# Hand-over of the normalised mixer output to the FFN: on-chip TensorE transposes into PSUM replace the blockwise Vector transpose and DRAM round trip, with the operand sums rescheduled around it

A Trainium2 kernel in Tile, reviewed for correctness before it was run.

## The reference

~~~python
import math
import jax, jax.numpy as jnp
from jax import lax
import numpy as np
D_MODEL = 1024
BATCH = 1
SEQ = 1024
DEPTH = 1
GRID_W = 64
CTX_LEN = 256
N_MIXERS = 2
M_HEADS = 4
M_DV = D_MODEL // M_HEADS
M_DK = M_DV // 2
M_CHUNK = 128
M_PROJ = 2 * M_HEADS * M_DK + 2 * M_HEADS * M_DV + 4 * M_HEADS
F_GROUPS = 8
F_GROUP_DIM = D_MODEL // F_GROUPS
FFN_DIM = 2816
CONV_W = 3
EPS = 1e-6
kernel_name = "hybrid_mlstm_fourier_dit_block"
def rmsnorm(x, g):
    x32 = x.astype(jnp.float32)
    y = x32 * lax.rsqrt(jnp.mean(x32 * x32, axis=-1, keepdims=True) + EPS)
    return (y * g.astype(jnp.float32)).astype(x.dtype)
def modulate(h, shift, scale):
    return h * (1 + scale[..., None, :]) + shift[..., None, :]
def _ctx_stream_needed(layer):
    return any(j % N_MIXERS == 0 for j in range(layer + 1, DEPTH))
def mlstm_project(h, w_in, b_in):
    B, T, _ = h.shape
    hk, hv = M_HEADS * M_DK, M_HEADS * M_DV
    p = h @ w_in + b_in
    q, k, v, o, gates = jnp.split(p, [hk, 2 * hk, 2 * hk + hv, 2 * hk + 2 * hv], axis=-1)
    def heads(t, d):
        return t.reshape(B, T, M_HEADS, d).transpose(0, 2, 1, 3).astype(jnp.float32)
    q = heads(q, M_DK)
    k = heads(k, M_DK) * (M_DK ** -0.5)
    v = heads(v, M_DV)
    g = gates.astype(jnp.float32).reshape(B, T, 4, M_HEADS).transpose(2, 0, 3, 1)
    fwd = (g[0], jax.nn.log_sigmoid(g[1]))
    bwd = (g[2], jax.nn.log_sigmoid(g[3]))
    return q, k, v, o, fwd, bwd
def mlstm_zero_state(B):
    return (jnp.zeros((B, M_HEADS, M_DK, M_DV), jnp.float32),
            jnp.zeros((B, M_HEADS, M_DK), jnp.float32),
            jnp.zeros((B, M_HEADS), jnp.float32))
def mlstm_chunk_scan(q, k, v, logi, logf, state0, with_outputs):
    B, H, T, _ = q.shape
    L = M_CHUNK
    nc = T // L
    def chunks(t):
        return jnp.moveaxis(t.reshape((B, H, nc, L) + t.shape[3:]), 2, 0)
    tri = jnp.tril(jnp.ones((L, L), dtype=bool))
    def step(carry, inp):
        C, n, m = carry
        qc, kc, vc, li, lf = inp
        b = jnp.cumsum(lf, axis=-1)
        bL = b[..., -1]
        g_s = bL[..., None] - b + li
        m_new = jnp.maximum(bL + m, jnp.max(g_s, axis=-1))
        a = jnp.exp(bL + m - m_new)
        ws = jnp.exp(g_s - m_new[..., None])
        C_new = a[..., None, None] * C + jnp.einsum('bhs,bhsd,bhse->bhde', ws, kc, vc)
        n_new = a[..., None] * n + jnp.einsum('bhs,bhsd->bhd', ws, kc)
        if not with_outputs:
            return (C_new, n_new, m_new), None
        dmat = jnp.where(tri, b[..., :, None] - b[..., None, :] + li[..., None, :], -jnp.inf)
        inter = b + m[..., None]
        m_t = jnp.maximum(inter, jnp.max(dmat, axis=-1))
        w_inter = jnp.exp(inter - m_t)
        s = jnp.einsum('bhtd,bhsd->bhts', qc, kc) * jnp.exp(dmat - m_t[..., None])
        num = w_inter[..., None] * jnp.einsum('bhtd,bhde->bhte', qc, C) + jnp.einsum('bhts,bhse->bhte', s, vc)
        den = w_inter * jnp.einsum('bhtd,bhd->bht', qc, n) + jnp.sum(s, axis=-1)
        h = num / jnp.maximum(jnp.abs(den), jnp.exp(-m_t))[..., None]
        return (C_new, n_new, m_new), h
    state, hs = lax.scan(step, state0, (chunks(q), chunks(k), chunks(v), chunks(logi), chunks(logf)))
    if with_outputs:
        hs = jnp.moveaxis(hs, 0, 2).reshape(B, H, T, M_DV)
    return hs, state
def mlstm_direction(q, k, v, gates, state0, reverse, with_outputs):
    logi, logf = gates
    if reverse:
        q, k, v = q[:, :, ::-1], k[:, :, ::-1], v[:, :, ::-1]
        logi, logf = logi[..., ::-1], logf[..., ::-1]
    h, state = mlstm_chunk_scan(q, k, v, logi, logf, state0, with_outputs)
    if reverse and with_outputs:
        h = h[:, :, ::-1]
    return h, state
def mlstm_readout(h, o, norm_g, w_out):
    B, H, T, _ = h.shape
    hn = h * lax.rsqrt(jnp.mean(h * h, axis=-1, keepdims=True) + EPS)
    hn = hn * norm_g.astype(jnp.float32).reshape(H, 1, M_DV)
    hn = hn.transpose(0, 2, 1, 3).reshape(B, T, H * M_DV)
    y = (hn * jax.nn.sigmoid(o.astype(jnp.float32))).astype(o.dtype)
    return y @ w_out
def mlstm_mixer(hx, hc, w_in, b_in, norm_g, w_out, ctx_outputs):
    B = hx.shape[0]
    s0 = mlstm_zero_state(B)
    qc, kc, vc, oc, gfc, gbc = mlstm_project(hc, w_in, b_in)
    hcf, st_f = mlstm_direction(qc, kc, vc, gfc, s0, False, ctx_outputs)
    hcb, st_b = mlstm_direction(qc, kc, vc, gbc, s0, True, ctx_outputs)
    qx, kx, vx, ox, gfx, gbx = mlstm_project(hx, w_in, b_in)
    hxf, _ = mlstm_direction(qx, kx, vx, gfx, st_f, False, True)
    hxb, _ = mlstm_direction(qx, kx, vx, gbx, st_b, True, True)
    yx = mlstm_readout(hxf + hxb, ox, norm_g, w_out)
    yc = mlstm_readout(hcf + hcb, oc, norm_g, w_out) if ctx_outputs else None
    return yx, yc
def fourier_mixer(h, w_out, b_out):
    B, T, D = h.shape
    hg = h.astype(jnp.float32).reshape(B, T, F_GROUPS, F_GROUP_DIM)
    y = jnp.real(jnp.fft.fft2(hg, axes=(1, 3), norm="ortho")).reshape(B, T, D).astype(h.dtype)
    return y @ w_out + b_out
def dwconv3(g, w, b, axis):
    n = g.shape[axis]
    pad = [(0, 0)] * g.ndim
    pad[axis] = (1, 1)
    gp = jnp.pad(g, pad)
    return (lax.slice_in_dim(gp, 0, n, axis=axis) * w[0]
            + lax.slice_in_dim(gp, 1, n + 1, axis=axis) * w[1]
            + lax.slice_in_dim(gp, 2, n + 2, axis=axis) * w[2] + b)
def conv_ffn(h, up_w, conv_w, conv_b, down_w, on_grid):
    u, g = jnp.split(h @ up_w, 2, axis=-1)
    if on_grid:
        B, T, F = g.shape
        rows = T // GRID_W
        g = dwconv3(g.reshape(B, rows, GRID_W, F), conv_w, conv_b, axis=2).reshape(B, T, F)
    else:
        g = dwconv3(g, conv_w, conv_b, axis=1)
    return (jax.nn.silu(g) * u) @ down_w
def setup_inputs(seed: int = 0) -> dict:
    key = jax.random.key(seed)
    ks = jax.random.split(key, 24)
    D, F = D_MODEL, FFN_DIM
    NA = (DEPTH + N_MIXERS - 1) // N_MIXERS
    NB = DEPTH // N_MIXERS
    nrm = jax.random.normal
    x = nrm(ks[0], (BATCH, SEQ, D), jnp.float32)
    c = nrm(ks[1], (BATCH, D), jnp.float32)
    ctx = nrm(ks[2], (BATCH, CTX_LEN, D), jnp.float32)
    c_ctx = nrm(ks[3], (D,), jnp.float32)
    ada_w = nrm(ks[4], (DEPTH, D, 6 * D), jnp.float32) * D ** -0.5
    ada_b = 0.02 * nrm(ks[5], (DEPTH, 6 * D), jnp.float32)
    pre_mix_g = 1.0 + 0.05 * nrm(ks[6], (DEPTH, D), jnp.float32)
    post_mix_g = 1.0 + 0.05 * nrm(ks[7], (DEPTH, D), jnp.float32)
    pre_ffn_g = 1.0 + 0.05 * nrm(ks[8], (DEPTH, D), jnp.float32)
    post_ffn_g = 1.0 + 0.05 * nrm(ks[9], (DEPTH, D), jnp.float32)
    ffn_up_w = nrm(ks[10], (DEPTH, D, 2 * F), jnp.float32) * D ** -0.5
    ffn_conv_w = nrm(ks[11], (DEPTH, CONV_W, F), jnp.float32) * CONV_W ** -0.5
    ffn_conv_b = 0.02 * nrm(ks[12], (DEPTH, F), jnp.float32)
    ffn_down_w = nrm(ks[13], (DEPTH, F, D), jnp.float32) * F ** -0.5
    m_in_w = nrm(ks[14], (NA, D, M_PROJ), jnp.float32) * D ** -0.5
    lin_b = 0.02 * nrm(ks[15], (NA, M_PROJ - 4 * M_HEADS), jnp.float32)
    f_base = jnp.linspace(3.0, 6.0, M_HEADS, dtype=jnp.float32)
    gn = 0.1 * nrm(ks[16], (NA, 4, M_HEADS), jnp.float32)
    gate_b = gn + jnp.stack([jnp.zeros_like(f_base), f_base, jnp.zeros_like(f_base), f_base])[None]
    m_in_b = jnp.concatenate([lin_b, gate_b.reshape(NA, 4 * M_HEADS)], axis=-1)
    m_norm_g = 1.0 + 0.05 * nrm(ks[17], (NA, M_HEADS * M_DV), jnp.float32)
    m_out_w = nrm(ks[18], (NA, M_HEADS * M_DV, D), jnp.float32) * (M_HEADS * M_DV) ** -0.5
    f_out_w = nrm(ks[19], (NB, D, D), jnp.float32) * D ** -0.5
    f_out_b = 0.02 * nrm(ks[20], (NB, D), jnp.float32)
    return {"x": x, "c": c, "ctx": ctx, "c_ctx": c_ctx,
            "ada_w": ada_w, "ada_b": ada_b,
            "pre_mix_g": pre_mix_g, "post_mix_g": post_mix_g,
            "pre_ffn_g": pre_ffn_g, "post_ffn_g": post_ffn_g,
            "ffn_up_w": ffn_up_w, "ffn_conv_w": ffn_conv_w, "ffn_conv_b": ffn_conv_b,
            "ffn_down_w": ffn_down_w,
            "m_in_w": m_in_w, "m_in_b": m_in_b, "m_norm_g": m_norm_g, "m_out_w": m_out_w,
            "f_out_w": f_out_w, "f_out_b": f_out_b}
def reference(x, c, ctx, c_ctx, ada_w, ada_b, pre_mix_g, post_mix_g, pre_ffn_g, post_ffn_g,
              ffn_up_w, ffn_conv_w, ffn_conv_b, ffn_down_w,
              m_in_w, m_in_b, m_norm_g, m_out_w, f_out_w, f_out_b):
    cx = jax.nn.silu(c)
    cc = jax.nn.silu(c_ctx)
    h_ctx = ctx
    for i in range(DEPTH):
        is_mlstm = (i % N_MIXERS) == 0
        j = i // N_MIXERS
        ctx_out = _ctx_stream_needed(i)
        sh1, sc1, g1, sh2, sc2, g2 = jnp.split(cx @ ada_w[i] + ada_b[i], 6, axis=-1)
        if is_mlstm or ctx_out:
            csh1, csc1, cg1, csh2, csc2, cg2 = jnp.split(cc @ ada_w[i] + ada_b[i], 6, axis=-1)
        hx = modulate(rmsnorm(x, pre_mix_g[i]), sh1, sc1)
        if is_mlstm:
            hc = modulate(rmsnorm(h_ctx, pre_mix_g[i]), csh1, csc1)
            yx, yc = mlstm_mixer(hx, hc, m_in_w[j], m_in_b[j], m_norm_g[j], m_out_w[j], ctx_out)
        else:
            yx = fourier_mixer(hx, f_out_w[j], f_out_b[j])
            if ctx_out:
                hc = modulate(rmsnorm(h_ctx, pre_mix_g[i]), csh1, csc1)
                yc = fourier_mixer(hc, f_out_w[j], f_out_b[j])
        x = x + g1[..., None, :] * rmsnorm(yx, post_mix_g[i])
        if ctx_out:
            h_ctx = h_ctx + cg1[..., None, :] * rmsnorm(yc, post_mix_g[i])
        hx = modulate(rmsnorm(x, pre_ffn_g[i]), sh2, sc2)
        yx = conv_ffn(hx, ffn_up_w[i], ffn_conv_w[i], ffn_conv_b[i], ffn_down_w[i], True)
        x = x + g2[..., None, :] * rmsnorm(yx, post_ffn_g[i])
        if ctx_out:
            hc = modulate(rmsnorm(h_ctx, pre_ffn_g[i]), csh2, csc2)
            yc = conv_ffn(hc, ffn_up_w[i], ffn_conv_w[i], ffn_conv_b[i], ffn_down_w[i], False)
            h_ctx = h_ctx + cg2[..., None, :] * rmsnorm(yc, post_ffn_g[i])
    return x
_drawn_inputs = setup_inputs
def setup_inputs(seed=0):
    import zlib
    import numpy as np
    out = dict(_drawn_inputs(seed))
    spreads = {}
    factors = {'ffn_conv_b': 7.751}
    for name, (base, spread) in spreads.items():
        noise = np.random.default_rng([zlib.crc32(name.encode()), seed]).standard_normal(out[name].shape)
        drawn = base * np.exp(spread * noise) if base else spread * noise
        out[name] = __import__('jax').numpy.asarray(drawn.astype(out[name].dtype))
    for name, factor in factors.items():
        out[name] = (out[name] * factor).astype(out[name].dtype)
    return out
~~~

## The kernel before

This version passed the check below.

Parts that the change does not touch are left out, as marked.

~~~python
from contextlib import ExitStack
import concourse.bass as bass
import concourse.tile as tile
from concourse import bass_utils, mybir
from concourse.masks import make_identity
from concourse._compat import with_exitstack
F32 = mybir.dt.float32
F32R = mybir.dt.float32r
AF = mybir.ActivationFunctionType
ALU = mybir.AluOpType
P = 128
D = 1024
T = 1024
TC = 256
H = 4
DK = 128
DV = 256
VA = DV + 2
F = 2816
KT = D // P
NF = F // P
NCH = T // P
NJ = NCH + 2
GW = 64
EPS = 1e-6
NEG = -1.0e30
U_Q, U_K, U_O = 0, 4, 8
U_OUT = 16
U_UP = U_OUT + 8
U_DN = U_UP + 2 * NF
C_ADAB = 0
C_QB, C_KB, C_OB = 48, 52, 56
C_NG = 64
C_PREMIX, C_POSTMIX, C_PREFFN, C_POSTFFN = 72, 80, 88, 96
C_CW = 104
C_CB = C_CW + 3 * NF
N_COLS = C_CB + NF
NP = NF // 2
NPRE = 10
@with_exitstack
def kernel_body(
    ctx: ExitStack,
    tc: tile.TileContext,
    x_perm: bass.AP,
# ... lines 45 to 56 left out
):
    nc = tc.nc
    pe, act, dve, pool = nc.tensor, nc.scalar, nc.vector, nc.gpsimd
    const = ctx.enter_context(tc.tile_pool(name="const", bufs=1))
    wraw = ctx.enter_context(tc.tile_pool(name="wraw", bufs=3))
    whl = ctx.enter_context(tc.tile_pool(name="whl", bufs=3))
    psum = ctx.enter_context(tc.tile_pool(name="psum", bufs=1, space=bass.MemoryType.PSUM))
    dram = ctx.enter_context(tc.tile_pool(name="dram", bufs=1, space=bass.MemoryType.DRAM))
    PS = psum.tile([P, 8, 512], F32, name="PS")
    N_SPARE = 2304
    mixer, prologue, left = ExitStack(), ExitStack(), ExitStack()
    def right(stack, name):
        return stack.enter_context(tc.tile_pool(name=name, bufs=1, side="right", reuse_waits="tile"))
    SPARE = right(mixer, "spare").tile([P, N_SPARE], F32, name="SPARE")
    lpool = left.enter_context(tc.tile_pool(name="lpool", bufs=1, side="left", reuse_waits="tile"))
    pro = right(prologue, "pro")
    A11 = pro.tile([P, 4, 2, 512], F32R, name="A11p")
    A12 = pro.tile([P, 4, 2, 512], F32R, name="A12p")
    DUMP = pro.tile([P, 1024], F32, name="DUMP")
    XS = pro.tile([P, 4, 1024], F32, name="XS", tag="xtc")
    W = pro.tile([P, 6224], F32, name="W")
    early = ExitStack()
    epool = early.enter_context(tc.tile_pool(name="epool", bufs=1, side="left", reuse_waits="tile"))
    EARLY = lpool.tile([P, 4, 1024], F32, name="EARLY", tag="ctx")
    O_CR = 4416
    def a(off, n):
        return W[:, off:off + n]
    ident = const.tile([P, P], F32, name="ident")
    make_identity(nc, ident)
    ones = const.tile([P, 1], F32, name="ones")
    dve.memset(ones, 1.0)
    mhalf = const.tile([P, 4], F32, name="mhalf")
    dve.memset(mhalf, -0.5)
    cols = const.tile([P, N_COLS], F32, name="cols")
    accs = const.tile([P, 44], F32, name="accs")
# ... lines 92 to 97 left out
    mask = const.tile([P, 2, P], F32, name="mask")
# ... lines 99 to 103 left out
    KS = DK ** -0.5
    dcol = const.tile([P, 8], F32, name="dcol")
# ... lines 106 to 109 left out
    A1 = const.tile([P, 2, KT], F32, name="A1")
    B1 = const.tile([P, 2, KT], F32, name="B1")
    A2 = const.tile([P, KT], F32, name="A2")
    B2 = const.tile([P, KT], F32, name="B2")
    G12 = const.tile([P, 2, KT], F32, name="G12")
    st = const.tile([P, 48], F32, name="st")
    hsp = dram.tile([2, D, 512], F32, name="hsp")
    osp = dram.tile([KT, 2, P, 512], F32, name="osp")
    x1sp = dram.tile([2, 4, P, D], F32, name="x1sp")
    x2sp = dram.tile([2, D, 512], F32, name="x2sp")
    asp = dram.tile([7 * NP, P, 512], F32, name="asp")
    bsp = dram.tile([2, NP, P, 1024], F32, name="bsp")
    esp = dram.tile([NPRE, P, 1024], F32, name="esp")
    mwsp = dram.tile([P, 2 * P], F32, name="mwsp")
    psp = dram.tile([8, P, 512], F32, name="psp")
    pvsp = dram.tile([2, P, 4, 272], F32, name="pvsp")
    qsp = dram.tile([H, P, 512], F32, name="qsp")
    ksp = dram.tile([H, P, 256], F32, name="ksp")
    vsp = dram.tile([H, NJ, P, DV], F32, name="vsp")
    def next_raw(n=1024):
        return wraw.tile([P, 1088], F32, name="raw")[:, :n]
# ... lines 131 to 134 left out
    def unit(src, n=1024, eng=dve):
        raw = load_raw(src, n)
        hi = whl.tile([P, 1024], F32R, name="whi")
        lo = whl.tile([P, 1024], F32R, name="wlo")
# ... lines 139 to 144 left out
    def mm3(o, lhs, rhs, first, last, skip=False):
        (lh, ll), (rh, rl) = lhs, rhs
        pe.matmul(o, lh, rh, start=first, stop=False, skip_group_check=skip)
        pe.matmul(o, lh, rl, start=False, stop=False, skip_group_check=skip)
        pe.matmul(o, ll, rh, start=False, stop=last, skip_group_check=skip)
    def mm3w(o, lhs, rhs, first, last, skip=False):
        (lh, ll), (rh, rl) = lhs, rhs
        pe.matmul(o, lh, rh, start=first, stop=False, skip_group_check=skip)
        pe.matmul(o, ll, rh, start=False, stop=False, skip_group_check=skip)
        pe.matmul(o, lh, rl, start=False, stop=last, skip_group_check=skip)
    def product(bank, wp, xo, more=False, each=lambda: None):
        for kk in range(4):
            mm3(PS[:, bank], (wp[0][:, kk * P:(kk + 1) * P], wp[1][:, kk * P:(kk + 1) * P]),
                (xo[:, kk, 0], xo[:, kk, 1]), kk == 0 and not more, kk == 3, skip=more)
            each()
# ... lines 160 to 177 left out
    def prepare_gradually(n):
        load_ahead(state["part"] + n)
        for _ in range(n):
# ... lines 181 to 183 left out
            hi = whl.tile([P, 1024], F32R, name="whi")
            lo = whl.tile([P, 1024], F32R, name="wlo")
# ... lines 186 to 196 left out
    def plain(idx):
        def prepare(raw):
            hi = whl.tile([P, 1024], F32R, name="whi")
            lo = whl.tile([P, 1024], F32R, name="wlo")
# ... lines 201 to 203 left out
    def wunit(srcs):
        hi = whl.tile([P, 1024], F32R, name="whi")
        lo = whl.tile([P, 1024], F32R, name="wlo")
# ... lines 207 to 212 left out
    manual = ExitStack()
    manual.enter_context(tc.manual_schedule(engines={mybir.EngineType.PE}))
    def vsub(p_, i, j, s):
        return (wva, wvb)[p_][i, j, s]
    NV = (272, 256)
# ... lines 218 to 221 left out
    def v_plain(p_, i, j, prelude=False):
# ... lines 223 to 230 left out
        def unit_of(s):
            def prepare(_):
                hi = whl.tile([P, 1024], F32R, name="whi")
                lo = whl.tile([P, 1024], F32R, name="wlo")
# ... lines 235 to 237 left out
        def both(_):
            hi = whl.tile([P, 1024], F32R, name="whi")
            lo = whl.tile([P, 1024], F32R, name="wlo")
# ... lines 241 to 253 left out
    def k_plain(idx):
        def prepare(raw):
            hi = whl.tile([P, 1024], F32R, name="whi")
            lo = whl.tile([P, 1024], F32R, name="wlo")
# ... lines 258 to 261 left out
    QK, V = [], []
    VB = {}
# ... lines 264 to 270 left out
    def v_block(p_, name, s):
        n = 2 * NV[p_]
        def prepare(_):
# ... lines 274 to 279 left out
            hi = whl.tile([P, 1024], F32R, name="whi")
            lo = whl.tile([P, 1024], F32R, name="wlo")
# ... lines 282 to 285 left out
    def pair_group(idx1, idx2, t2=None):
        first = not pair0
        blk = pair0 if first else {}
        def load(raws=None):
            r1, r2 = raws or (next_raw(), next_raw())
            nc.sync.dma_start(r2, w[idx2])
            nc.sync.dma_start(r1, w[idx1])
            blk.update(b11=r1[:, :512], b21=r1[:, 512:], b12=r2[:, :512], b22=r2[:, 512:])
        def sums(i):
            b11, b21, b12, b22 = [blk[n] for n in ("b11", "b21", "b12", "b22")]
            d, x0, x1 = ((b11, b12, b11), (b12, b22, b12), (blk["t2"], b22, b11), (b21, b21, blk["t2"]))[i]
            pool.tensor_tensor(d, x0, x1, op=ALU.subtract)
        def w67(_):
            if not first:
                blk["t2"] = t2() if t2 else blk["b22"]
                for i in range(4):
                    sums(i)
            return wunit([blk["t2"], blk["b12"]])
        if first:
            blk.update(load=load, sums=sums, b22=None, t2=None)
        end = len(items) + 2
        items.append((None if first else load, lambda _: wunit([blk["b22"]]), 0 if first else 2, end))
# ... lines 308 to 318 left out
    V_ORDER = ("t2", "t3", "t1", "b22", "t4")
    PAIRS = [("q", h) for h in range(H)] + [("o", ft) for ft in range(0, KT, 2)]
# ... lines 321 to 339 left out
    RS = a(0, T + TC)
    RING = [a(1280 + i * 512, 512) for i in range(4)]
    VBC = [a(3328 + i * 272, 272) for i in range(4)]
    def rstd_of(dst, ssum, n, width=1):
        dve.tensor_scalar(dst, ssum, 1.0 / n, EPS, op0=ALU.mult, op1=ALU.add)
        pool.tensor_tensor(dst, dst, mhalf[:, :width], op=ALU.pow)
    def stat(i, src):
        xs = load_raw(src)
        act.activation(xs, xs, AF.Square, accum_out=st[:, i:i + 1])
        rstd_of(st[:, i:i + 1], st[:, i:i + 1], D)
    def stat_rows(s0, n, bank, keep=True):
        for i in range(n):
            pe.matmul(PS[:, bank + i // 4, i % 4 * P:(i % 4 + 1) * P],
                      st[:, s0 + i:s0 + i + 1].broadcast_to([P, P]), ident, start=True, stop=True)
        if keep:
            keep_rows(s0, n, bank)
    def keep_rows(s0, n, bank):
        for i in range(0, n, 4):
            m = min(4, n - i) * P
            act.copy(RS[:, (s0 + i) * P:(s0 + i) * P + m], PS[:, bank + i // 4, :m])
    AW = [pool_.tile([P, n, 1024], F32, name=f"AW{tag}", tag=tag)
          for pool_, n, tag in ((epool, 4, "quarter0"), (epool, 4, "quarter1"), (lpool, 8, "half1"))]
    ada_slots = [t[:, i] for t, n in zip(AW, (4, 4, 8)) for i in range(n)]
    def ada_dot(raw, which, dst, dest):
        dve.scalar_tensor_tensor(dest, raw, 1.0, sil[which], op0=ALU.mult, op1=ALU.mult, accum_out=dst)
    def ada_mix(kt, which):
        s, t = accs[:, 2 * which:2 * which + 1], accs[:, 2 * which + 1:2 * which + 2]
        for i, dst in ((2 * kt, s), (2 * kt + 1, t)):
            if which == 0:
                nc.sync.dma_start(ada_slots[i], ada[i])
            ada_dot(ada_slots[i], which, dst, DUMP)
        ada_put(kt, which)
    def ada_put(kt, which):
# ... lines 373 to 383 left out
    def norm_bias(xt, kt, which):
        act.activation(xt, xt, AF.Identity, bias=B1[:, which, kt:kt + 1])
    def first_half(kt):
        return (A11, A12)[kt // 4][:, kt % 4]
    squares = RS[:, 512:1024]
    startup = ExitStack()
    startup.enter_context(tc.manual_schedule(engines={mybir.EngineType.DVE, mybir.EngineType.Activation, mybir.EngineType.Pool}))
    for kt in range(1, KT):
        nc.sync.dma_start(XS8[:, kt], xT_in[kt, :, 0:512])
# ... lines 393 to 424 left out
    warm(5)
    def put_first(m, dst, bias):
        act.activation(dst, PS[:, m], AF.Identity, bias=bias)
    oi = [0]
# ... lines 429 to 456 left out
    for kt in range(KT):
# ... lines 458 to 470 left out
        if kt == KT - 1:
            for i in range(2):
                stat(8 + i, ctx_in[i * P:(i + 1) * P, :])
            XT2 = epool.tile([P, KT, 512], F32, name="XT2", tag="quarter0")
# ... lines 475 to 498 left out
    for m in range(8):
        t = EARLY[:, m // 2, (m % 2) * 512:(m % 2 + 1) * 512]
        if m < 4:
            put_first(m, t, first_bias(m))
            nc.sync.dma_start(qsp[m], t)
            if m == 3:
                CX = lpool.tile([P, KT, 256], F32, name="CX", tag="half1")
# ... lines 506 to 510 left out
    GT = const.tile([P, NJ, 16], F32, name="GT")
    cr_i = [0]
    def cr(n):
        cr_i[0] += 1
        o = O_CR + (cr_i[0] % 7) * 258
        return a(o, n)
    def v_product(bank, p_, xo, more=False, step=lambda q: None, done=lambda q: None):
        n = NV[p_]
        for s in range(2):
# ... lines 520 to 529 left out
    XTC, OPS = [], {}
    def make_ctx(kt):
        def f2():
            if not XTC:
                XTC.append(epool.tile([P, KT, 2, 256], F32R, name="XTC", tag="quarter1"))
# ... lines 535 to 538 left out
        return [(0, lambda: norm_scale(CX[:, kt], kt, 1, 1024, 256)), (0.8, f2), (1.6, f3)]
    def put(name, k, src, eng):
        split(OPS[name][:, k, 0], OPS[name][:, k, 1], src, eng)
    def make_ops(k):
# ... lines 543 to 551 left out
        def g5():
            if not OPS:
                t = lpool.tile([P, 2, 4, 2, 512], F32R, name="XB", tag="half1")
                OPS.update(S2=t[:, 0], S3=t[:, 1])
                OPS["S4"] = lpool.tile([P, 4, 2, 512], F32R, name="XC", tag="ctx")
# ... lines 557 to 570 left out
    def late_ops():
        OPS["S1"] = epool.tile([P, 4, 2, 512], F32R, name="XA", tag="quarter1")
        for k in range(4):
            put("S1", k, XT2[:, k], dve)
        OPS["A22"] = epool.tile([P, 4, 2, 512], F32R, name="XD", tag="quarter0")
# ... lines 576 to 581 left out
    N_V, T_V, T_C = 32, 0.69, 1.35
# ... lines 583 to 661 left out
    QK += [qkv.tile([P, 4608], F32, name=f"QK{i}") for i in range(2)]
    VF = [qkv.tile([P, 5160], F32, name=f"V{i}") for i in range(2)]
# ... lines 664 to 674 left out
    ADA = {4: 4, 5: 4, ("v", 0): 8, 6: 3, ("v", 1): 6, 7: 7}
# ... lines 676 to 693 left out
    u_t = const.tile([P, P], F32, name="u_t")
    ws_t = const.tile([P, P], F32, name="ws_t")
    fl_t = const.tile([P, P], F32, name="fl_t")
    a_t = const.tile([P, P], F32, name="a_t")
# ... lines 698 to 769 left out
    def v_areas(p_):
        n = NV[p_]
        U, Z = [QK[0][:, o:o + 1088].rearrange("p (q n) -> p q n", q=4)[:, :, :n] for o in (0, 1088)]
# ... lines 773 to 779 left out
    def v_pair(p_, slots):
        n = NV[p_]
        U, Z, vd, vb = v_areas(p_)
        va, vb_ = v_ap(2 * p_), v_ap(2 * p_ + 1)
        def each(bank, dst, base, m=n):
            for q in range(4):
                with tc.high_priority(60):
# ... lines 787 to 815 left out
    def tile_pair(m, slots, step=lambda: None, tail=None):
# ... lines 817 to 822 left out
        U, Z = area[:, 512 * par:512 * par + 512], area[:, 1024:1536]
# ... lines 824 to 876 left out
    hss = const.tile([P, H, NCH], F32, name="hss")
    MB = {}
    n_kp = [0] * H
    def key(h, d, j):
        z, second = h % 2, h > 1
        KP, KF = MB["KP"][z], MB["KF"][z]
# ... lines 883 to 907 left out
    def state_sum(h, d, j, ck):
        c, kp = ck
        pe.matmul(bank_d(h, d), kp, v_ap(h)[:, c, :257], start=True, stop=True)
    def state_step(h, d, j, src, dst):
        col = 64 * d + 10 * h + j
        if src is None:
# ... lines 914 to 948 left out
    def unit_(h, i):
        z, k0 = h % 2, 8 * (h // 2)
        CF, ES, HB, HTB = MB["CF"][z], MB["ES"][h // 2][z], MB["HB"][h // 2][z], MB["HT"][h // 2][z]
        B_T, B_N = 4 * z, 4 * z + 1
        Sp = PS[:, B_T:B_T + 1, P:2 * P]
        HT = HTB.rearrange("p (b c r) -> p b c r", b=8, c=4)
        t = [bc(h, i // 2, d) for d in range(2)]
        slots = (i % 2, 1 - i % 2)
        E = ES[:, (i % 2) * 256:][:, :256].rearrange("p (d t) -> p d t", d=2)
# ... lines 958 to 1009 left out
    YT, HS = [], []
# ... lines 1011 to 1026 left out
    def y_hi(half, f2, es=(0, 1)):
        for e in es:
            ft = 2 * f2 + e
            act.activation(yT(half, ft, 0), hn_sg(half, f2)[0][:, e], AF.Copy, scale=ng(ft))
    def y_lo(half, f2, es=(0, 1)):
        for e in es:
# ... lines 1033 to 1039 left out
    BW = [backward(h) for h in range(2)]
    def halves(t):
        return [t[:, 0:512], t[:, 512:1024]]
    def begin_scan():
        t = lpool.tile([P, 8192], F32, name="SA1", tag="half1")
        for n, o, size in (("KF", 0, 1024), ("CB", 1024, NCH * VA), ("CF", 3088, 2 * VA), ("KP", 3604, 384)):
            MB[n] = [t[:, z * 3988 + o:][:, :size] for z in range(2)]
        t = lpool.tile([P, 4096], F32, name="HBT", tag="ctx")
# ... lines 1048 to 1078 left out
    assert not rest
    manual.close()
    manual.enter_context(tc.manual_schedule(engines={getattr(mybir.EngineType, e) for e in ("PE", "Activation", "DVE", "Pool")}))
    early.close()
    hpool = left.enter_context(tc.tile_pool(name="hpool", bufs=1, side="left", reuse_waits="tile"))
    SA0 = hpool.tile([P, 8192], F32, name="SA0", tag="half0")
# ... lines 1085 to 1095 left out
    N = len(seq)
# ... lines 1097 to 1112 left out
    def y_tiles():
        YT.append(hpool.tile([P, KT, 2, 512], F32R, name="YT0", tag="half0"))
        HS.append(lpool.tile([P, 2, 2, 2, 512], F32, name="HS", tag="ctx"))
# ... lines 1116 to 1148 left out
    for u in range(N + 8):
# ... lines 1150 to 1185 left out
        for f, args in beside[u]:
            f(*args)
    manual.close()
    y_step(0, 2)
    y_step(0, 3)
    YT.append(lpool.tile([P, KT, 2, 512], F32R, name="YT1", tag="half1"))
    mixer.close()
    fpool = ctx.enter_context(tc.tile_pool(name="fpool", bufs=1, side="right", reuse_waits="tile"))
    def operand(pool_, i):
        return pool_.tile([P, 4, 2, 512], F32R, name=f"xa{i}", tag=f"xa{i}")
    A11, A12 = operand(fpool, 0), operand(fpool, 1)
    AR = fpool.tile([P, 12800], F32, name="AR")
    XL = AR[:, 0:4096].rearrange("p (q d) -> p q d", q=4)
    YB = AR[:, 4096:6144].rearrange("p (q d) -> p q d", q=4)
    GR = AR[:, 8192:9216]
    ss_m = const.tile([P, 8], F32, name="ss_m")
    rs2 = const.tile([P, NCH], F32, name="rs2")
    ctx.enter_context(tc.manual_schedule(engines={mybir.EngineType.PE}))
    for f in range(NPRE):
        plain(U_UP + 2 * f)
    TW = [AR[:, 8192 + i * 512:8704 + i * 512] for i in range(4)]
    def group(f):
        blk = {}
        def load():
            rg, ru = load_raw(w[U_UP + 2 * f]), load_raw(w[U_UP + 2 * f + 1])
            blk.update(b11=rg[:, :512], b21=rg[:, 512:], b12=ru[:, :512], b22=ru[:, 512:])
        def first(names):
            def prepare(_):
# ... lines 1214 to 1217 left out
                pool.tensor_tensor(t4, blk["b21"], t2, op=ALU.subtract)
                blk.update(t1=t1, t2=t2, t3=t3, t4=t4)
                return wunit([blk[n] for n in names])
            return prepare
        def more(names):
            return lambda _: wunit([blk[n] for n in names])
        names = [["t2", "t3"], ["t1", "t4"]] if f < NPRE else [["b11", "t2"], ["t3", "t1"], ["b21", "t4"]]
        end = len(items) + len(names)
        items.append((load, first(names[0]), 2, end))
# ... lines 1227 to 1230 left out
    DOWN = [("w", 0, 0), ("t", 1, 1), ("w", 1, 0), ("t", 0, 0), ("w", 1, 1), ("t", 0, 1), ("t", 1, 0)]
# ... lines 1232 to 1244 left out
    N_DU = (7 * NP + 1) // 2
    for u in range(N_DU):
        down_unit(u)
    def g_row(g):
        for c in range(2):
            for j in range(4):
                ct = 4 * c + j
                pe.matmul(PS[:, 4 + c, j * P:(j + 1) * P], G12[:, g, ct:ct + 1].broadcast_to([P, P]), ident,
                          start=True, stop=True)
            act.copy(GR[:, c * 512:(c + 1) * 512], PS[:, 4 + c])
    def scr(q):
        o = 9216 + 512 * (q % 2)
        return AR[:, o:o + 512]
    def first_half(q):
        act.activation(scr(q), PS[:, q], AF.Square, accum_out=ss_m[:, q:q + 1])
        dve.tensor_scalar(ss_m[:, q:q + 1], ss_m[:, q:q + 1], D * EPS, None, op0=ALU.add)
        dve.tensor_tensor(YB[:, q], PS[:, q], GR[:, :512], op=ALU.mult)
    def out_gemm(nk, lhs, plan, tail=0):
        nu = nk // 2
        def block(un, k0, q, ch):
# ... lines 1265 to 1269 left out
        for ch in range(2):
            tl = tail if ch else 0
            for u in range(nu - tl):
                un = take()
                for q in range(4):
                    block(un, 2 * u, q, ch)
                for g in plan.get(n, ()):
                    g()
                n += 1
            if tl:
                uns = [take(ahead=2 - t) for t in range(tl)]
                for q in range(4):
                    for t, un in enumerate(uns):
                        block(un, 2 * (nu - tl + t), q, ch)
                    for g in plan.get(n, ()):
                        g()
                    n += 1
    def post_norm(q):
        xl = XL[:, q]
        s = ss_m[:, 4 + q:5 + q]
        def f1():
            act.activation(scr(q), PS[:, 4 + q], AF.Square, accum_out=s)
            dve.tensor_scalar(s, s, ss_m[:, q:q + 1], 1.0 / D, op0=ALU.add, op1=ALU.mult)
            pool.tensor_tensor(s, s, mhalf[:, 0:1], op=ALU.pow)
        def f2():
            dve.scalar_tensor_tensor(scr(q), PS[:, 4 + q], s, GR[:, 512:], op0=ALU.mult, op1=ALU.mult)
            dve.scalar_tensor_tensor(xl[:, :512], YB[:, q], s, xl[:, :512], op0=ALU.mult, op1=ALU.add)
            pool.tensor_tensor(xl[:, 512:], scr(q), xl[:, 512:], op=ALU.add)
        return [f1, f2]
    def diagonal(finish):
        stages = [finish(q) for q in range(4)]
        n = len(stages[0])
        return [[stages[d - i][i] for i in (4, 1, 0, 2, 3) if i < n and 0 <= d - i < 4] for d in range(n + 3)]
    area = {}
    def mixer_finish(half):
        def finish(q):
            i = half * 4 + q
            r = rs2[:, i:i + 1]
            def xn():
                return HS[0][:, q % 2].rearrange("p a b t -> p (a b t)")[:, :1024]
            def f3():
                act.activation(xn(), XL[:, q], AF.Square, accum_out=r)
                rstd_of(r, r, D)
            def f4():
                act.activation(xn(), XL[:, q], AF.Copy, scale=r)
            def f5():
                TS = area["TS"].rearrange("p (b q r) -> p b q r", b=32, q=4)
                dve.transpose(TS[:, :, q], xn())
                nc.sync.dma_start(x1sp[half, q], XL[:, q])
                if q == 3:
                    for e in range(2):
                        dst = x2sp[half, e * 512:(e + 1) * 512].rearrange("(b f) (c t) -> c f b t", f=32, c=4)
                        for c in range(4):
                            act.dma_start(dst[c], TS[c * 32:(c + 1) * 32, 16 * e:16 * (e + 1)]
                                              .rearrange("p b q r -> p b (q r)"))
            return post_norm(q) + [f3, f4, f5]
        return finish
    def affine2(t, kt):
        act.activation(t, t, AF.Identity, scale=A2[:, kt:kt + 1], bias=B2[:, kt:kt + 1])
    A11X = AR[:, 6144:8192].rearrange("p (k t) -> p k t", k=4)
    A12X = AR[:, 10240:12288].rearrange("p (k t) -> p k t", k=4)
    A21X = AR[:, 4096:6144].rearrange("p (k t) -> p k t", k=4)
    A22X = A12X
    def load_x2(t, half, e):
        nc.sync.dma_start(t, x2sp[half, e * 512:(e + 1) * 512].rearrange("(k p) t -> p k t", p=P))
    def put(o, kk, src, eng=dve):
        split(o[:, kk, 0], o[:, kk, 1], src, eng)
    def make_first(kk, e):
        t = (A11X, A12X)[e][:, kk]
        affine2(t, kk + 4 * e)
        put((A11, A12)[e], kk, t)
    load_ahead(3)
    g_row(0)
    def firsts(q0):
        return [lambda q=q: first_half(q) for q in range(q0, q0 + 2)]
    HS.append([AR[:, o:o + 2048].rearrange("p (a e t) -> p a e t", a=2, e=2) for o in (6144, 10240)])
    for f2 in range(2):
        y_load(1, f2)
    def y_next(f2):
# ... lines 1349 to 1351 left out
    def load_x(half, q):
        return lambda: nc.sync.dma_start(XL[:, q], x_perm[half, q])
    plan = {u: [lambda u=u: y_next(u)] for u in range(4)}
    for q in range(4):
        plan[2 + q // 2].append(load_x(0, q))
    dg = diagonal(mixer_finish(0))
    plan.update({4: firsts(0), 5: firsts(2)})
    for q in range(4):
        plan[6 + q] = dg[q]
    out_gemm(KT, lambda k, lo: yT(0, k, lo), plan, tail=2)
    area["TS"] = hpool.tile([P, 4096], F32, name="TS", tag="half0")
    plan = {0: dg[4] + dg[5], 1: dg[6] + dg[7], 2: [lambda: load_x2(A11X, 0, 0), lambda: load_x2(A12X, 0, 1)]}
    dg = diagonal(mixer_finish(1))
    plan[3] = [load_x(1, q) for q in range(4)]
    plan[4] = firsts(0) + firsts(2)
    mf = [lambda kk=kk, e=e: make_first(kk, e) for e in range(2) for kk in range(4)]
    plan[5] = mf[:3]
    for q in range(4):
        plan[6 + q] = dg[q] + mf[3 + 2 * q:5 + 2 * q]
    out_gemm(KT, lambda k, lo: yT(1, k, lo), plan, tail=2)
    def conv(f, src, dst):
        cw = [cols[:, C_CW + t * NF + f:C_CW + t * NF + f + 1] for t in range(3)]
        act.activation(dst, src, AF.Identity, scale=cw[1], bias=cols[:, C_CB + f:C_CB + f + 1])
        g3 = src.rearrange("p (r t) -> p r t", t=GW)
        c3 = dst.rearrange("p (r t) -> p r t", t=GW)
        dve.scalar_tensor_tensor(c3[:, :, 1:], g3[:, :, :GW - 1], cw[0], c3[:, :, 1:], op0=ALU.mult, op1=ALU.add)
        dve.scalar_tensor_tensor(c3[:, :, :GW - 1], g3[:, :, 1:], cw[2], c3[:, :, :GW - 1], op0=ALU.mult, op1=ALU.add)
        act.activation(dst, dst, AF.Silu)
    def early(f):
        o = 1024 * (f % 4 if f > 1 else 10 + f)
        return AR[:, o:o + 512], AR[:, o + 512:o + 1024], AR[:, o:o + 1024]
    XO = {}
    def sum_steps():
        def s3(kk):
            affine2(A21X[:, kk], kk)
            dve.tensor_tensor(A11X[:, kk], A11X[:, kk], A21X[:, kk], op=ALU.subtract)
            put(XO["S3"], kk, A11X[:, kk])
        def s1(kk):
            dve.tensor_tensor(A21X[:, kk], A21X[:, kk], A22X[:, kk], op=ALU.add)
            put(XO["S1"], kk, A21X[:, kk], pool)
        def s2(kk):
            affine2(A22X[:, kk], kk + 4)
            dve.tensor_tensor(A11X[:, kk], A22X[:, kk], A11X[:, kk], op=ALU.subtract)
            put(XO["S2"], kk, A11X[:, kk])
        def s22(kk):
            put(XO["A22"], kk, A22X[:, kk], pool)
        def s4(kk):
            t = A21X[:, kk]
            affine2(t, kk + 4)
            dve.tensor_tensor(t, t, A11X[:, kk], op=ALU.subtract)
            put(XO["S4"], kk, t)
        return [[lambda g=g, kk=kk: g(kk) for kk in range(4)] for g in (s3, s2, s1, s22, s4)]
    def keep(f):
        nc.sync.dma_start(esp[f], early(f)[2])
    def run(*groups):
        for g in groups:
            for x in g:
                x()
    prev = None
    for f in range(NPRE):
        wp = take(ahead=1)
        product(f % 4, wp[0], A11)
        if f == 0:
            run(dg[4], dg[5])
        with tc.high_priority(60):
            act.copy(early(f)[0], PS[:, f % 4])
        if f == 1:
            run(dg[6])
        elif f == 2:
            left.close()
            apool = ctx.enter_context(tc.tile_pool(name="apool", bufs=1, side="left", reuse_waits="tile"))
            A22, S1, S2, S3, S4 = [operand(apool, i) for i in range(2, 7)]
            XO.update(A22=A22, S1=S1, S2=S2, S3=S3, S4=S4)
            sums = sum_steps()
            load_x2(A21X, 1, 0)
        elif f == NPRE - 3:
            run(sums[0][:2])
        elif f == NPRE - 2:
            run(sums[1][:2])
        elif f == NPRE - 1:
            run(sums[2][:2])
        if f:
            product((f - 1) % 4, prev[1], A12, more=True)
            conv(f - 1, PS[:, (f - 1) % 4], early(f - 1)[1])
        if f == 1:
            run(dg[7])
        elif f == NPRE - 3:
            run(sums[0][2:])
        elif f == NPRE - 2:
            run(sums[1][2:])
        elif f == NPRE - 1:
            run(sums[2][2:])
            load_x2(A21X, 0, 1)
        if f:
            keep(f - 1)
        if f == 2:
            load_x2(A22X, 1, 1)
        prev = wp
    f = NPRE - 1
    product(f % 4, prev[1], A12, more=True)
    conv(f, PS[:, f % 4], early(f)[1])
    keep(f)
    run(sums[3])
    wk_u3, wk_u2, _, _, wk_c1 = [AR[:, i * 512:512 + i * 512] for i in range(5)]
    aTs = []
    ring = [(0, 0), (1, 4), (1, 5), (1, 3), (0, 1)]
    a_slots = [6144, 7168, 10240, 11264]
    N_A = 7 * NP
    def aT(m, lo):
        return aTs[m // 4][:, m % 4, lo]
    def a_stage(j):
        o = a_slots[j % 4]
        return AR[:, o:o + 1024].rearrange("p (e t) -> p e t", e=2)
    def a_load(j):
        n = min(2, N_A - 2 * j)
        if n > 0:
            nc.sync.dma_start(a_stage(j)[:, :n], asp[2 * j:2 * j + n].rearrange("e p t -> p e t"))
    def a_split(j):
        if 2 * j >= N_A:
            return
        if j % 2 == 0:
            r, i = ring[j // 2 % 5]
            aTs.append(operand((fpool, apool)[r], i))
        t = a_stage(j)
        for e in range(min(2, N_A - 2 * j)):
# ... lines 1477 to 1479 left out
    def a_pair(f, j):
        if f == NF - 1:
            a_split(j)
            a_split(j + 1)
    EV0, EV1, OD0, OD1 = [AR[:, 4096 + i * 512:4608 + i * 512] for i in range(4)]
    SS = [AR[:, 10240 + i * 512:10752 + i * 512] for i in range(4)]
    TB = [[AR[:, o:o + 512] for o in os] for os in ((6144, 6656, 7168, 7680), (1024, 1536, 2560, 12288))]
# ... lines 1487 to 1498 left out
    def s_sums(i):
        s1, s2, s3, s4 = SS
        dve.tensor_tensor(s1, EV1, OD1, op=ALU.add)
        dve.tensor_tensor(s3, EV0, EV1, op=ALU.subtract)
        dve.tensor_tensor(s2, s1, EV0, op=ALU.subtract)
        dve.tensor_tensor(s4, OD0, s2, op=ALU.subtract)
        for p_, t in ((P2, OD0), (P4, OD1), (P5, s1), (P7, s3), (P6, s2), (P3, s4)):
            nc.sync.dma_start(asp[p_ * NP + i], t)
    T_0 = NPRE
    for f in range(NF):
        b = 4 * (f % 2)
# ... lines 1510 to 1514 left out
        if f == NF - 1:
            for j in range(4):
                a_load(j)
        e0 = 6144 + 1024 * (f % 2) if 0 < f < NPRE else 3072
        wk_p1, wk_c0 = AR[:, e0:e0 + 512], AR[:, e0 + 512:e0 + 1024]
        if f < NPRE:
            nc.sync.dma_start(AR[:, e0:e0 + 1024], esp[f])
            w6, w7 = take()
        else:
# ... lines 1524 to 1526 left out
            a_pair(f, 0)
        product(b + 1, w6, S2)
        dve.tensor_tensor(wk_u2, PS[:, b + 1], wk_p1, op=ALU.add)
        a_pair(f, 2)
        if f >= NPRE:
            w7, w5 = take()
        product(b + 2, w7, S3)
        dve.tensor_tensor(wk_u3, PS[:, b + 2], wk_u2, op=ALU.add)
        a_pair(f, 4)
        if f < NPRE:
            w5, w4 = take()
        product(b + 3, w5, S1)
        dve.tensor_tensor(u1, PS[:, b + 3], wk_u3, op=ALU.add)
        a_pair(f, 6)
        if f == 0:
            run(sums[4])
        if f >= NPRE:
            w2, w4 = take()
            product(b, w2, A12, more=True)
            conv(f, PS[:, b], wk_c0)
            a_pair(f, 8)
        product(b + 2, w4, A22, more=True)
        dve.tensor_tensor(g1, PS[:, b + 2], wk_u2, op=ALU.add)
        if T_0 <= f < T_0 + NP:
            t_sums(f - T_0)
        w3, = take()
        product(b + 3, w3, S4, more=True)
        conv(f, g1, wk_c1)
        dve.tensor_tensor(u0, PS[:, b + 3], wk_u2, op=ALU.add)
# ... lines 1556 to 1561 left out
    def load_x1(half, q):
        def f():
            for k in range(4):
                nc.sync.dma_start(XL[k * 32:(k + 1) * 32, q], x1sp[half, k, q * 32:(q + 1) * 32])
        return f
    for j in range(10, 14):
        a_load(j)
    UU = apool.tile([P, 8, 512], F32, name="UU", tag="xa6")
    CC = apool.tile([P, 8, 512], F32, name="CC", tag="xa2")
    U2 = [UU[:, q] for q in range(4)]
    U5 = [UU[:, 4 + q] for q in range(4)]
    CL = slice(0, 512), slice(512, 1024)
    def known(q, src, c):
        act.activation(scr(q), src, AF.Square, accum_out=ss_m[:, q:q + 1])
        dve.tensor_scalar(ss_m[:, q:q + 1], ss_m[:, q:q + 1], D * EPS, None, op0=ALU.add)
        dve.tensor_tensor(YB[:, q], src, GR[:, CL[c]], op=ALU.mult)
    def down_finish(half):
        c = 1 - half
        base = (U5, U2)[half]
        def finish(q):
            i = half * 4 + q
            xl, cc, s = XL[:, q], CC[:, q], ss_m[:, 4 + q:5 + q]
            def f0():
                dve.tensor_tensor(cc, PS[:, q], base[q], op=ALU.add)
            def f1():
                act.activation(scr(q), cc, AF.Square, accum_out=s)
                dve.tensor_tensor(CC[:, 4 + q], cc, GR[:, CL[c]], op=ALU.mult)
                dve.tensor_scalar(s, s, ss_m[:, q:q + 1], 1.0 / D, op0=ALU.add, op1=ALU.mult)
# ... lines 1590 to 1600 left out
    def v2(q):
        dve.tensor_tensor(CC[:, q], PS[:, 4 + q], U5[q], op=ALU.add)
        dve.tensor_tensor(U2[q], PS[:, 4 + q], U2[q], op=ALU.add)
        known(q, CC[:, q], 1)
    plan = {u: [] for u in range(N_DU + 6)}
    plan[1].append(lambda: g_row(1))
    plan[5] += each(lambda q: act.copy(U2[q], PS[:, q]))
    plan[10] += each(lambda q: dve.tensor_tensor(U2[q], PS[:, 4 + q], U2[q], op=ALU.add))
    plan[16] += each(lambda q: known(q, PS[:, q], 0))
    plan[21] += each(lambda q: dve.tensor_tensor(U5[q], PS[:, 4 + q], U2[q], op=ALU.add))
    for i, g in enumerate(diagonal(down_finish(0))):
        plan[27 + i] += g
    plan[32] += each(v2)
    for q in range(4):
        plan[18 + q].append(load_x1(0, q))
        plan[33 + (q > 1)].append(load_x1(1, q))
    TAIL = 3
    dg = diagonal(down_finish(1))
    for q in range(4):
        plan[N_DU - TAIL + q] += dg[q]
    def down_block(m, q, un):
        p_, i = divmod(m, NP)
        bank = 4 * (p_ % 2) + q
        mm3(PS[:, bank], (aT(m, 0)[:, q * P:(q + 1) * P], aT(m, 1)[:, q * P:(q + 1) * P]), un,
            i == 0 and p_ != P2, i == NP - 1, skip=p_ == P2)
    for u in range(N_DU - TAIL):
# ... lines 1627 to 1630 left out
        if u % 2:
            a_split(u + 9)
            a_split(u + 10)
        run(plan[u])
    uns = [x for t in range(TAIL) for x in take(ahead=TAIL - 1 - t)]
    for q in range(4):
        for e, un in enumerate(uns):
            down_block(2 * (N_DU - TAIL) + e, q, un)
        run(plan[N_DU - TAIL + q])
    run(*dg[4:])
def _pack(inp):
    import numpy as np
# ... lines 1643 to 1690 left out
    return {
        "x_perm": g["x"][0].reshape(2, 4, 4, 32, D).transpose(0, 2, 1, 3, 4).reshape(2, 4, P, D),
        "xT_in": g["x"][0].T.reshape(KT, P, T),
        "ctx_in": g["ctx"][0], "ctxT_in": g["ctx"][0].T.reshape(KT, P, TC),
        "crow": np.stack([g["c"][0], g["c_ctx"]]),
        "ada": ada, "cols_in": cols, "vbias_in": vbias, "wp0": wp0, "wva": wv[0], "wvb": wv[1], "w": w,
    }
_ARGS = ["x_perm", "xT_in", "ctx_in", "ctxT_in", "crow", "ada", "cols_in", "vbias_in", "wp0", "wva", "wvb", "w"]
def kernel(**inputs):
# ... lines 1700 to 1707 left out
    for name in _ARGS:
        v = _np.ascontiguousarray(packed[name])
        arrays[f"in_{name}_dram"] = v
        args.append(nc.dram_tensor(f"in_{name}_dram", v.shape, _mybir.dt.from_np(v.dtype), kind="ExternalInput").ap())
    args.append(nc.dram_tensor("out_0_dram", (T, D), F32, kind="ExternalOutput").ap())
# ... lines 1713 to 1718 left out
~~~

## The change

The normalised rows after the mixer have to become feature-major operands for the up-projection. The earlier version transposed 32x32 blocks on the Vector engine, wrote them to a DRAM scratch and loaded them back. This version keeps all four row tiles of a half in the free `HS` tile and transposes them on TensorE into whichever four PSUM banks are idle. ScalarE applies the affine step straight from PSUM, A12 and A22 stay in PSUM while they are split, and the Winograd sums are spread over the first ten up-projection steps, with S4 rebuilt from the split parts of A12.

~~~diff
--- before.py
+++ after.py
@@ -115,9 +115,8 @@
     st = const.tile([P, 48], F32, name="st")
     hsp = dram.tile([2, D, 512], F32, name="hsp")
     osp = dram.tile([KT, 2, P, 512], F32, name="osp")
     x1sp = dram.tile([2, 4, P, D], F32, name="x1sp")
-    x2sp = dram.tile([2, D, 512], F32, name="x2sp")
     asp = dram.tile([7 * NP, P, 512], F32, name="asp")
     bsp = dram.tile([2, NP, P, 1024], F32, name="bsp")
     esp = dram.tile([NPRE, P, 1024], F32, name="esp")
     mwsp = dram.tile([P, 2 * P], F32, name="mwsp")
@@ -1299,45 +1298,36 @@
     def diagonal(finish):
         stages = [finish(q) for q in range(4)]
         n = len(stages[0])
         return [[stages[d - i][i] for i in (4, 1, 0, 2, 3) if i < n and 0 <= d - i < 4] for d in range(n + 3)]
-    area = {}
+    def xn(q):
+        return HS[0].rearrange("p a b e t -> p (a b e t)")[:, q * 1024:(q + 1) * 1024]
+    def turn(e, bank):
+        for kk in range(4):
+            for q in range(4):
+                pe.transpose(PS[:, bank + kk].rearrange("p (c q r) -> p q c r", c=4, q=4)[:, q], xn(q)[:, (4 * e + kk) * P:(4 * e + kk + 1) * P], ident)
     def mixer_finish(half):
         def finish(q):
             i = half * 4 + q
             r = rs2[:, i:i + 1]
-            def xn():
-                return HS[0][:, q % 2].rearrange("p a b t -> p (a b t)")[:, :1024]
             def f3():
-                act.activation(xn(), XL[:, q], AF.Square, accum_out=r)
+                act.activation(xn(q), XL[:, q], AF.Square, accum_out=r)
                 rstd_of(r, r, D)
             def f4():
-                act.activation(xn(), XL[:, q], AF.Copy, scale=r)
+                act.activation(xn(q), XL[:, q], AF.Copy, scale=r)
             def f5():
-                TS = area["TS"].rearrange("p (b q r) -> p b q r", b=32, q=4)
-                dve.transpose(TS[:, :, q], xn())
                 nc.sync.dma_start(x1sp[half, q], XL[:, q])
-                if q == 3:
-                    for e in range(2):
-                        dst = x2sp[half, e * 512:(e + 1) * 512].rearrange("(b f) (c t) -> c f b t", f=32, c=4)
-                        for c in range(4):
-                            act.dma_start(dst[c], TS[c * 32:(c + 1) * 32, 16 * e:16 * (e + 1)]
-                                              .rearrange("p b q r -> p b (q r)"))
             return post_norm(q) + [f3, f4, f5]
         return finish
-    def affine2(t, kt):
-        act.activation(t, t, AF.Identity, scale=A2[:, kt:kt + 1], bias=B2[:, kt:kt + 1])
+    def affine2(dst, bank, kt):
+        act.activation(dst, PS[:, bank], AF.Identity, scale=A2[:, kt:kt + 1], bias=B2[:, kt:kt + 1])
     A11X = AR[:, 6144:8192].rearrange("p (k t) -> p k t", k=4)
-    A12X = AR[:, 10240:12288].rearrange("p (k t) -> p k t", k=4)
     A21X = AR[:, 4096:6144].rearrange("p (k t) -> p k t", k=4)
-    A22X = A12X
-    def load_x2(t, half, e):
-        nc.sync.dma_start(t, x2sp[half, e * 512:(e + 1) * 512].rearrange("(k p) t -> p k t", p=P))
     def put(o, kk, src, eng=dve):
         split(o[:, kk, 0], o[:, kk, 1], src, eng)
     def make_first(kk, e):
-        t = (A11X, A12X)[e][:, kk]
-        affine2(t, kk + 4 * e)
+        t = PS[:, kk] if e else A11X[:, kk]
+        affine2(t, kk if e else 4 + kk, kk + 4 * e)
         put((A11, A12)[e], kk, t)
     load_ahead(3)
     g_row(0)
     def firsts(q0):
@@ -1358,17 +1348,17 @@
     plan.update({4: firsts(0), 5: firsts(2)})
     for q in range(4):
         plan[6 + q] = dg[q]
     out_gemm(KT, lambda k, lo: yT(0, k, lo), plan, tail=2)
-    area["TS"] = hpool.tile([P, 4096], F32, name="TS", tag="half0")
-    plan = {0: dg[4] + dg[5], 1: dg[6] + dg[7], 2: [lambda: load_x2(A11X, 0, 0), lambda: load_x2(A12X, 0, 1)]}
+    plan = {0: dg[4] + dg[5], 1: dg[6] + dg[7]}
+    mf = [[lambda kk=kk, e=e: make_first(kk, e) for kk in range(4)] for e in range(2)]
+    plan[2] = [lambda: turn(0, 4)] + mf[0]
     dg = diagonal(mixer_finish(1))
     plan[3] = [load_x(1, q) for q in range(4)]
     plan[4] = firsts(0) + firsts(2)
-    mf = [lambda kk=kk, e=e: make_first(kk, e) for e in range(2) for kk in range(4)]
-    plan[5] = mf[:3]
+    plan[5] = [lambda: turn(1, 0)] + mf[1]
     for q in range(4):
-        plan[6 + q] = dg[q] + mf[3 + 2 * q:5 + 2 * q]
+        plan[6 + q] = dg[q]
     out_gemm(KT, lambda k, lo: yT(1, k, lo), plan, tail=2)
     def conv(f, src, dst):
         cw = [cols[:, C_CW + t * NF + f:C_CW + t * NF + f + 1] for t in range(3)]
         act.activation(dst, src, AF.Identity, scale=cw[1], bias=cols[:, C_CB + f:C_CB + f + 1])
@@ -1382,26 +1372,25 @@
         return AR[:, o:o + 512], AR[:, o + 512:o + 1024], AR[:, o:o + 1024]
     XO = {}
     def sum_steps():
         def s3(kk):
-            affine2(A21X[:, kk], kk)
             dve.tensor_tensor(A11X[:, kk], A11X[:, kk], A21X[:, kk], op=ALU.subtract)
             put(XO["S3"], kk, A11X[:, kk])
-        def s1(kk):
-            dve.tensor_tensor(A21X[:, kk], A21X[:, kk], A22X[:, kk], op=ALU.add)
-            put(XO["S1"], kk, A21X[:, kk], pool)
         def s2(kk):
-            affine2(A22X[:, kk], kk + 4)
-            dve.tensor_tensor(A11X[:, kk], A22X[:, kk], A11X[:, kk], op=ALU.subtract)
+            dve.tensor_tensor(A11X[:, kk], PS[:, 4 + kk], A11X[:, kk], op=ALU.subtract)
             put(XO["S2"], kk, A11X[:, kk])
         def s22(kk):
-            put(XO["A22"], kk, A22X[:, kk], pool)
+            put(XO["A22"], kk, PS[:, 4 + kk])
+        def s1(kk):
+            t = PS[:, 4 + kk]
+            dve.tensor_tensor(t, t, A21X[:, kk], op=ALU.add)
+            put(XO["S1"], kk, t)
         def s4(kk):
             t = A21X[:, kk]
-            affine2(t, kk + 4)
-            dve.tensor_tensor(t, t, A11X[:, kk], op=ALU.subtract)
-            put(XO["S4"], kk, t)
-        return [[lambda g=g, kk=kk: g(kk) for kk in range(4)] for g in (s3, s2, s1, s22, s4)]
+            pool.tensor_tensor(t, A12[:, kk, 0].bitcast(F32), A11X[:, kk], op=ALU.subtract)
+            pool.tensor_tensor(t, t, A12[:, kk, 1].bitcast(F32), op=ALU.add)
+            put(XO["S4"], kk, t, pool)
+        return [[lambda g=g, kk=kk: g(kk) for kk in range(4)] for g in (s3, s2, s22, s1, s4)]
     def keep(f):
         nc.sync.dma_start(esp[f], early(f)[2])
     def run(*groups):
         for g in groups:
@@ -1416,43 +1405,37 @@
         with tc.high_priority(60):
             act.copy(early(f)[0], PS[:, f % 4])
         if f == 1:
             run(dg[6])
-        elif f == 2:
-            left.close()
-            apool = ctx.enter_context(tc.tile_pool(name="apool", bufs=1, side="left", reuse_waits="tile"))
-            A22, S1, S2, S3, S4 = [operand(apool, i) for i in range(2, 7)]
-            XO.update(A22=A22, S1=S1, S2=S2, S3=S3, S4=S4)
-            sums = sum_steps()
-            load_x2(A21X, 1, 0)
-        elif f == NPRE - 3:
-            run(sums[0][:2])
-        elif f == NPRE - 2:
-            run(sums[1][:2])
-        elif f == NPRE - 1:
-            run(sums[2][:2])
+        elif f > 3:
+            run(sums[f - 4][:2])
         if f:
             product((f - 1) % 4, prev[1], A12, more=True)
             conv(f - 1, PS[:, (f - 1) % 4], early(f - 1)[1])
         if f == 1:
             run(dg[7])
-        elif f == NPRE - 3:
-            run(sums[0][2:])
-        elif f == NPRE - 2:
-            run(sums[1][2:])
-        elif f == NPRE - 1:
-            run(sums[2][2:])
-            load_x2(A21X, 0, 1)
+        elif f == 2:
+            turn(0, 4)
+            for kk in range(4):
+                affine2(A21X[:, kk], 4 + kk, kk)
+        elif f == 3:
+            turn(1, 4)
+            for kk in range(4):
+                affine2(PS[:, 4 + kk], 4 + kk, kk + 4)
+            left.close()
+            apool = ctx.enter_context(tc.tile_pool(name="apool", bufs=1, side="left", reuse_waits="tile"))
+            A22, S1, S2, S3, S4 = [operand(apool, i) for i in range(2, 7)]
+            XO.update(A22=A22, S1=S1, S2=S2, S3=S3, S4=S4)
+            sums = sum_steps() + [()]
+        elif f > 3:
+            run(sums[f - 4][2:])
         if f:
             keep(f - 1)
-        if f == 2:
-            load_x2(A22X, 1, 1)
         prev = wp
     f = NPRE - 1
     product(f % 4, prev[1], A12, more=True)
     conv(f, PS[:, f % 4], early(f)[1])
     keep(f)
-    run(sums[3])
     wk_u3, wk_u2, _, _, wk_c1 = [AR[:, i * 512:512 + i * 512] for i in range(5)]
     aTs = []
     ring = [(0, 0), (1, 4), (1, 5), (1, 3), (0, 1)]
     a_slots = [6144, 7168, 10240, 11264]
@@ -1537,10 +1520,8 @@
             w5, w4 = take()
         product(b + 3, w5, S1)
         dve.tensor_tensor(u1, PS[:, b + 3], wk_u3, op=ALU.add)
         a_pair(f, 6)
-        if f == 0:
-            run(sums[4])
         if f >= NPRE:
             w2, w4 = take()
             product(b, w2, A12, more=True)
             conv(f, PS[:, b], wk_c0)
~~~

## The check

The check is the build for the chip, then a run in the instruction-level simulator with its race detector on. The run must end, and the outputs must be finite and agree with the reference within bounds. The ways it can end:

A. it passes
B. a data race: two accesses to the same memory (SBUF, PSUM or DRAM) that nothing orders, a PSUM bank conflict among them
C. a semaphore race: a wait that different increments can meet, or an increment or clear that is not ordered with a wait and can change what the wait sees
D. deadlock or hang: instructions wait on each other for ever, whether the build finds the cycle, the simulator stops, or the run times out
E. NaN or inf turns up in an output or on the way
F. wrong values: finite, but they differ from the reference by more than the check allows
G. a read of memory that was never written or still holds another tile's data, or an access out of bounds
H. the build refuses the kernel: no space, an operand or instruction that the hardware rules do not allow, or a check of the builder such as low-precision accumulation
I. the chip stops the program with an error

## The review, before the run

**Layout.** `x_perm` puts token c·128 + q·32 + r on partition c·32 + r of tile q. `turn` writes tile q through `"p (c q r) -> p q c r"` at index q, so column (c, r) lands at c·128 + q·32 + r. This is the token order the old DRAM path produced. Features (4e+kk)·128 onward go to bank+kk, and the affine index is kk + 4e. Safe.

**Staging in `HS[0]`.** The tile holds 2·2·2·512 = 4096 floats, exactly four slices of 1024.
- Half 0: the last `f4` (q=3) is in `dg[6]`, run at plan[1] of the second GEMM. `turn(0, 4)` follows at plan[2] and `turn(1, 0)` at plan[5].
- Half 1 first writes `xn(0)` in `dg[2]`, at plan[8], after both turns.
- Half 1's `f4` for q=3 runs at f=1, and its turns run at f=2 and f=3.
- `left.close()` now follows the last turn, so the `apool` tiles wait on a release that already covers these reads.

**Banks 4-7, second GEMM.** Their previous reader is half 0's `f2` for q=3, in `dg[4]` at plan[0]. The transposes and `mf[0]` run at plan[2]. Channel 1 starts accumulating only after plan[3].

**Banks 0-3, second GEMM.** Channel 0 closes after n=3, and `firsts` reads the banks at plan[4]. `turn(1, 0)` then overwrites them while the open groups are in banks 4-7, so no zero region is shared. The in-place affine and the split into `A12` precede `product(0, ..., A11)`.

**Banks 4-7, first up loop.** `product` uses only f % 4. A21 is drained to `A21X` at f=2. A22 stays in PSUM from f=3, is read by `s2` (f=5) and `s22` (f=6), and is overwritten by `s1` (f=7). The next matmul there is at f=1 of the second loop. `PS` is one tile, so the framework orders same-bank accesses between engines.

**Start flags.** Each bank receives four transposes. A later start clears the bits but leaves the data, as the Trainium skill's PSUM page says, and nothing accumulates onto them. `stat_rows` already fills banks in quarters this way.

**Lists.** `sum_steps() + [()]` has six entries, and f = 4..9 indexes 0..5. S3, S2, A22, S1 and S4 are all complete before the second loop.

**AR overlaps.**
- `A21X` shares 4096:6144 with `YB`, last read in `dg[4]` at f=0.
- `A11X` at 6144:8192 is untouched by `early`, whose slots are 0:4096 and 10240:12288.
- `s4` reuses `A21X` after `s1` has read it, and the tile's dependencies order the two.

**Numerics.** S4 becomes (A12hi − S2) + A12lo. The two parts restore A12 to nearly fp32, and one extra rounding is negligible. An fp32 transpose only moves values.

**Engine rules.** Vector instructions take at most one PSUM input: `s2`, and `s1` in place. In `s4` the two `pool.tensor_tensor` calls touch only `A12`, `A11X` and `A21X`, all in SBUF. The splits with a PSUM source use the default `dve`, and only `S4`, with its SBUF source, passes `pool`.

**Deadlock.** TensorE runs in written order. Each turn depends on earlier ScalarE work and earlier PSUM reads, and neither depends on `apool` tiles or later matmuls. No cycle appears.

**Leftovers.** No visible line still uses `x2sp`, `load_x2`, `area["TS"]` or `A12X`.

**Least trusted place.** `pe.transpose(PS[...][:, q], ...)` passes a [128, 4, 32] output for a [128, 128] input, so a strict shape check in the builder would refuse it. Next is the elided body of `split`: if its high part were written by GpSimd whatever `eng` says, the PSUM sources would be refused. The `eng` argument and the choice of `pool` only for an SBUF source speak against that.

Chances: A 83%, B 3%, C 1%, D 3%, E 1%, F 3%, G 1%, H 5%, I 0%.

Forecast: A

## The result

The version passed the check. It also gave the right result on a Trainium2 chip.

## Which parts matter

Each of these was run through the same check:

- the change without its part at lines 119 to 119 (from `x2sp = dram.tile([2, D, 512], F32, name="x2sp")`) of the kernel before: passed the check

## Why

The check passed and the chip result was right. The only part-removal run kept the line `x2sp = dram.tile([2, D, 512], F32, name="x2sp")` and also passed. It shows only that an unused scratch tile is harmless. The rest is read from the code.

**Staging rows until the transposes.** `turn` reads `xn(q)` for all four q, and `HS[0]` holds 2·2·2·512 = 4096 floats, exactly four slices of 1024.
- For half 0, `f4` of q=3 is in `dg[6]`, run at plan[1] of the second GEMM. The turns stand at plan[2] and plan[5].
- Half 1 first writes `xn(0)` in `dg[2]`, at plan[8], after both.
- Had the two-slice form `q % 2` been kept, tiles 2 and 3 would have replaced tiles 0 and 1 before any transpose (not run).

**Life of the staging tile.** Half 1's turns run at f == 2 and f == 3, and `left.close()` now follows `turn(1, 4)`. In its old place at the top of f == 2, the pool holding `HS[0]` would have been closed before the turns were written (not run).

**Banks 4–7 in the second GEMM.** `f2` of q=3 for half 0 reads the last channel-1 sum in `dg[4]`, at plan[0]. `turn(0, 4)` and `mf[0]` are at plan[2]. Channel 1 starts only after plan[3].

**Banks 0–3 in the second GEMM.** Channel 0 ends with the fourth unit. `firsts` reads these banks at plan[4], and `turn(1, 0)` follows at plan[5]. Placing that turn before `firsts` would have destroyed the channel-0 sums (not run).

**Banks 4–7 in the first up loop.** The products there use `f % 4` and stay in banks 0–3. The last read of half 1's channel-1 sums in banks 4–7 is in `dg[4]` at f == 0. A21 is drained to `A21X` at f == 2, then A22 takes the same banks at f == 3. All of `PS` is one tile, so the framework's dependency tracking orders TensorE against the readers.

**Order of the sums.** The list is now `(s3, s2, s22, s1, s4)`. Since `s1` overwrites A22 in PSUM with `dve.tensor_tensor(t, t, A21X[:, kk], op=ALU.add)`, `s22` has to split A22 first. The old order, with `s1` before `s22`, would have put S1 into the A22 operand (not run). The algebra holds: S3 = A11 − A21, S2 = A22 − S3, S1 = A22 + A21, and S4 = A12 − S2. With `sum_steps() + [()]`, f = 4..9 indexes entries 0..5.

**Engine limits.** GpSimd has no PSUM port, according to the Trainium skill's PSUM page. `s22` and `s1` therefore lost the `pool` argument, and only S4, with its SBUF source, passes it. Each visible Vector instruction has at most one PSUM input, which is the limit on that page.

**Layout and numbers.** Column (c, r) of tile q goes to c·128 + q·32 + r, the token that `x_perm` holds in that row. The transposed data are fp32. S4 is rebuilt from A12's high and low parts, which costs only a small rounding.

**Not settled.** The body of `split` and the matmul block of `out_gemm` are left out, so the bank of each channel is inferred from `first_half` and `post_norm`. No run moved a turn, reordered the sums or closed the pool earlier.

## On a chip

A simulator pass alone, even with bank conflicts among what the race detector looks for, would leave open whether the PSUM accesses ever collide on silicon, which the Trainium skill's PSUM page says raises an error and can corrupt data. The stated result shows no sign of that in the run made, since the output on a Trainium2 chip was right; nothing shown speaks of the time the kernel took.

## The review in hindsight

The forecast was right. What decided it was following each group of four banks from its last reader to the transposes and on to the next accumulation, in the second GEMM and the up loop, together with the count of `HS[0]` slices against the turns.

The review's least trusted place was the `[128, 4, 32]` output of `pe.transpose`, and the build accepted it. That doubt was reasonable, because no printed line states the builder's shape rule.

One step was stated without its reason. The review lists that `s22` reads A22 and that `s1` overwrites it, but does not point out that the old order of the list would now be wrong. Comparing the two `return` lines of `sum_steps` shows the reordering, and the in-place `s1` shows that it is needed.

## What to carry to other kernels

When a DRAM hand-over is replaced by operands that stay in PSUM, list for each bank the last reader of the old contents, the write, every later reader, and the next accumulation. When an update is changed to work in place, check that every other reader of the old value now comes earlier in the code. Check too that no GpSimd instruction takes the new PSUM source, since that engine has no PSUM access.
